# A change to a kernel

A Trainium2 kernel in raw Bass. Each change is traced through the code before it is run; then its result is given, and at the end why.

## The inputs

From the reference program:

~~~python
D_MODEL = 1024
BATCH = 1
SEQ = 512
DEPTH = 2
DEC_BATCH = 8
DEC_SEQ = 1
PAST_LEN = 256
PAGE_SIZE = 128
N_A = DEPTH // 2
N_B = DEPTH - N_A
HEAD_DIM = 64
N_HEADS = D_MODEL // (2 * HEAD_DIM)
QK_DIM = N_HEADS * 2 * HEAD_DIM
V_DIM = N_HEADS * 2 * HEAD_DIM
D_FF = ((8 * D_MODEL // 3 + 255) // 256) * 256
CONV_WIDTH = 31
ROPE_THETA = 10000.0
Q_BLOCK = 128
EPS = 1e-6
LAMBDA_STD = 0.1
kernel_name = "yoco_conformer_diffattn_step"
_drawn_inputs = setup_inputs
def setup_inputs(seed: int = 0) -> dict:
    key = jax.random.key(seed)
    ks = jax.random.split(key, 32)
    n_pages = PAST_LEN // PAGE_SIZE
    n_pool = (DEC_BATCH * n_pages * 5) // 4
    f32 = jnp.float32
    nrm = lambda k, shape, s: jax.random.normal(k, shape, f32) * s
    gain = lambda k, shape: 1.0 + 0.02 * jax.random.normal(k, shape, f32)
    page_table = jax.random.permutation(ks[5], n_pool)[:DEC_BATCH * n_pages]
    page_table = page_table.reshape(DEC_BATCH, n_pages).astype(jnp.int32)
    return {
        "x_prompt": nrm(ks[0], (BATCH, SEQ, D_MODEL), 1.0),
        "x_sample": nrm(ks[1], (DEC_BATCH, DEC_SEQ, D_MODEL), 1.0),
        "state_conv": nrm(ks[2], (N_A, DEC_BATCH, CONV_WIDTH - 1, D_MODEL), 0.5),
        "cache_k": nrm(ks[3], (n_pool, PAGE_SIZE, N_HEADS, 2 * HEAD_DIM), 1.0),
        "cache_v": nrm(ks[4], (n_pool, PAGE_SIZE, N_HEADS, 2 * HEAD_DIM), 1.0),
        "page_table": page_table,
        "norm_ffn": gain(ks[6], (DEPTH, 2, D_MODEL)),
        "ffn_w_in": nrm(ks[7], (DEPTH, 2, D_MODEL, 2 * D_FF), D_MODEL ** -0.5),
        "ffn_w_out": nrm(ks[8], (DEPTH, 2, D_FF, D_MODEL), D_FF ** -0.5),
        "norm_mix": gain(ks[9], (DEPTH, D_MODEL)),
        "conv_w_in": nrm(ks[10], (N_A, D_MODEL, 2 * D_MODEL), D_MODEL ** -0.5),
        "conv_b_in": nrm(ks[11], (N_A, 2 * D_MODEL), 0.02),
        "conv_dw": nrm(ks[12], (N_A, CONV_WIDTH, D_MODEL), CONV_WIDTH ** -0.5),
        "conv_dw_b": nrm(ks[13], (N_A, D_MODEL), 0.02),
        "conv_ln_g": gain(ks[14], (N_A, D_MODEL)),
        "conv_ln_b": nrm(ks[15], (N_A, D_MODEL), 0.02),
        "conv_w_out": nrm(ks[16], (N_A, D_MODEL, D_MODEL), D_MODEL ** -0.5),
        "conv_b_out": nrm(ks[17], (N_A, D_MODEL), 0.02),
        "kv_norm": gain(ks[18], (D_MODEL,)),
        "w_kv": nrm(ks[19], (D_MODEL, QK_DIM + V_DIM), D_MODEL ** -0.5),
        "w_q": nrm(ks[20], (N_B, D_MODEL, QK_DIM), D_MODEL ** -0.5),
        "lambda_q1": nrm(ks[21], (N_B, HEAD_DIM), LAMBDA_STD),
        "lambda_k1": nrm(ks[22], (N_B, HEAD_DIM), LAMBDA_STD),
        "lambda_q2": nrm(ks[23], (N_B, HEAD_DIM), LAMBDA_STD),
        "lambda_k2": nrm(ks[24], (N_B, HEAD_DIM), LAMBDA_STD),
        "subln_g": gain(ks[25], (N_B, 2 * HEAD_DIM)),
        "w_o": nrm(ks[26], (N_B, V_DIM, D_MODEL), V_DIM ** -0.5),
        "norm_final": gain(ks[27], (D_MODEL,)),
    }
def setup_inputs(seed=0):
    import zlib
    import numpy as np
    out = dict(_drawn_inputs(seed))
    spreads = {}
    factors = {'norm_ffn': 3.76,
     'norm_mix': 2.667,
     'conv_b_in': 2.754,
     'conv_ln_g': 3.259,
     'conv_ln_b': 2.867,
     'kv_norm': 2.906,
     'lambda_q1': 4.077,
     'lambda_k1': 6.874,
     'subln_g': 41.346,
     'norm_final': 9.702,
     'conv_b_out': 5.392}
    for name, (base, spread) in spreads.items():
        noise = np.random.default_rng([zlib.crc32(name.encode()), seed]).standard_normal(out[name].shape)
        drawn = base * np.exp(spread * noise) if base else spread * noise
        out[name] = __import__('jax').numpy.asarray(drawn.astype(out[name].dtype))
    for name, factor in factors.items():
        out[name] = (out[name] * factor).astype(out[name].dtype)
    return out
~~~

## The kernel

This version passes the check below. Parts that the changes do not touch are left out, as marked.

~~~python
import math
from contextlib import ExitStack
import numpy as np
import concourse.bass as bass
from concourse import mybir
from concourse.alu_op_type import AluOpType as ALU
F32 = mybir.dt.float32
F32R = mybir.dt.float32r
BF16 = mybir.dt.bfloat16
I32 = mybir.dt.int32
ACT = mybir.ActivationFunctionType
AX = mybir.AxisListType
P = 128
D = 1024
KD = D // P
SEQ = 512
NS = 8
T = SEQ + NS
HALF = T // 2
FF = 2816
KF = FF // P
HEADS = 8
HD = 64
# ... lines 24 to 26 left out
NPG = PAST // PAGE
NPOOL = NS * NPG * 5 // 4
EPS = 1e-6
# ... lines 30 to 37 stand in the diff
GW = 2 * P
NEG = -1.0e30
LOG_EXP_SET = 6
VEC = {}
_at = 0
for _name, _n in (("ffn", 4 * KD), ("mix", 2 * KD), ("kv", KD), ("final", KD), ("b_in", 2 * KD),
# ... lines 44 to 58 left out
    def __init__(self, kind, tiles, chunks, weights, f=0, part=0):
        self.kind, self.tiles, self.chunks, self.weights, self.f, self.part = kind, tiles, chunks, weights, f, part
        self.groups = PARTS[part] // 2 if kind == "up" else chunks // 4
        self.items = ITEMS * self.groups if kind == "up" else chunks
        self.final = kind in ("conv_out", "o") or kind == "down" and part == len(PARTS) - 1
        self.chunk0 = self.unit0 = self.pair0 = self.h0 = self.group0 = self.set = self.next = self.prev = None
def plan(w_in, w_out, c_in, c_out, w_kv, w_q, w_o):
    def blocks(w, part):
        v = w.rearrange("(j b p) (a c) -> a b p j c", b=2, p=P, a=2)
        at = PART_AT[part] * P
# ... lines 69 to 76 left out
    def square(w):
        v = w.rearrange("(k p) (m c) -> p m k c", p=P, c=P)
        return lambda c: v[:, c, :, :]
    def ffn(f):
        made = []
        for part, n in enumerate(PARTS):
# ... lines 83 to 89 left out
    for ph in phases:
        ph.chunk0, ph.unit0, ph.pair0, ph.h0, ph.group0 = item, unit, pairs, h, group
# ... lines 92 to 101 left out
        if ph.kind in ("conv_in", "k", "q") or ph.kind == "up" and ph.part == 0:
            ph.set = sets
            sets += 1
        elif ph.kind in ("v", "up"):
# ... lines 106 to 109 left out
def trunk(nc, xT, vec_d, cst_d, rope_d, lam_d, stateT, state, cache_k, cache_v, pages, w_in, w_out, c_in, c_out,
# ... lines 111 to 114 left out
    for ph in phases:
        KIND.setdefault(ph.kind, []).append(ph)
    last_phase = phases[-1]
    with ExitStack() as ctx:
        def sb(name, shape, dt=F32):
            return ctx.enter_context(nc.sbuf_tensor(name, shape, dt))
        def sem(name):
            return ctx.enter_context(nc.semaphore(name))
        cursor = [-(-nc.sbuf_base // 32) * 32]
        top = cursor[0]
        def place(name, shape, dt=F32, at=None):
            size = int(np.prod(shape[1:])) * (2 if dt == BF16 else 4)
            if at is None:
                at = cursor[0]
# ... lines 129 to 132 left out
        xg_hi = place("xg_hi", [P, KD, T], F32R)
# ... lines 134 to 142 left out
        sq = place("sq", [P, 2, T])
# ... lines 144 to 172 left out
        XG, HH, HL = where["xg_hi"][0], where["h_hi"][0], where["h_lo"][0]
        room = MIX * T * 4
        def over(base, size, items):
            made, at = [], base
            for name, shape in items:
                made.append(place(name, shape, at=at))
                at = where[name][1]
            assert at <= base + size, (items, at - base - size)
            return made
# ... lines 182 to 201 left out
        class Room:
            def __init__(self, name, combos_at, raw_at, up_at, hi_at, lo_at):
                def put(what, shape, offset, dt=F32):
                    return place(f"{what}_{name}", shape, dt, at=XG + offset)
                self.x_hi = put("xs_hi", [P, PAIRS, 7, HALF], combos_at, F32R)
                self.x_lo = put("xs_lo", [P, PAIRS, 7, HALF], combos_at + PAIRS * 7 * HALF * 4, F32R)
# ... lines 208 to 210 left out
                self.h_lo = put("hs_lo", [P, KD, T], lo_at, F32R)
        low = Room("low", 0, 79040, 103616, 62400, 108160)
        high = Room("high", 66560, 0, 24576, 33280, 49920)
# ... lines 214 to 220 stand in the diff
            (n, [P, HD]) for n in ("own", "dec_o", "dec_sq", "dec_n")] + [("z_dec", [P, NS, HEADS, 2])])
        at_dec = [place("at_dec0", [P, NS * HD], at=where["acc"][0]), place("at_dec1", [P, NS * HD], at=where["sq"][0] + T * 4)]
        K_SLOTS = [page[:, i, :] for i in range(4)]
        V_FIRST = [page[:, 4, :], page[:, 5, :], spare[:, 0, :], spare[:, 1, :], page_4[:, :]]
        V_ALL = K_SLOTS + V_FIRST
        BATCH = NS // 2
        ps_all = ctx.enter_context(nc.psum_tensor("ps_all", [P, 8, 512], F32))
# ... lines 228 to 234 stand in the diff
        s1_added, s2_added, s3_added, s4_added = ([sem(f"s{k}_added{i}") for i in range(2)] for k in range(1, 5))
        p1_copied, taken, gate_made, h_made = sem("p1_copied"), sem("taken"), sem("gate_made"), sem("h_made")
        x_copied, x_summed, x_made = sem("x_copied"), sem("x_summed"), sem("x_made")
        in_past = sem("in_past")
        hi_made = sem("hi_made")
        weights_ready = sem("weights_ready")
# ... lines 241 to 245 left out
        xg_hi_made = sem("xg_hi_made")
        xg_ready = sem("xg_ready")
        squared = sem("squared")
        summed = sem("summed")
# ... lines 250 to 253 left out
        rstd_made = sem("rstd_made")
# ... lines 255 to 319 left out
        block = ctx.enter_context(nc.Block())
        class Item:
            def __init__(self, ph, c):
                self.ph, self.c = ph, c
                self.group, self.i = (ph.group0 + c // ITEMS, c % ITEMS) if ph.kind == "up" else (None, None)
        items = [Item(ph, c) for ph in phases for c in range(ph.items)]
# ... lines 326 to 331 stand in the diff
        filled = [0] * 10
        need = [0] * 10
        landed = {}
        for ph in phases:
# ... lines 336 to 348 stand in the diff
                landed[ph.chunk0 + c] = (s, filled[s])
                of_phase.append((s, need[s], ph.weights(c), None, None))
                need[s] = ph.chunk0 + c + 1
            raw_loads.append(of_phase)
        def raw_of(ph, s, width=KD * P):
            return raw[:, s, 0:width] if s < 4 else rooms[ph.f].raw[:, s - 4, 0:width]
        def adds_of(ph, g):
            second = in_second(ph, g)
            return 16 * sum(1 for it in items if it.i == 0 and it.group <= ph.group0 + g
                            and in_second(it.ph, it.group - it.ph.group0) == second)
        def bank_of(g, i):
            return (0, 2, 4, 6, 2, 0, 4)[i] if g % 2 == 0 else (6, 2, 4, 0, 2, 6, 4)[i]
        def sums_of(ph, g, i):
            return ITEMS * (ph.group0 + g) + TAKEN_BY[i]
# ... lines 363 to 370 stand in the diff
            return vec[:, at:at + 1]
        def at(tensor, m):
            return tensor[:, m, :]
        def gain(s, k):
            name, i = (("ffn", 0), ("mix", 0), ("ffn", 1), ("kv", 0), ("ffn", 2), ("mix", 1), ("ffn", 3))[s]
            return col(name, KD * i + k)
        SET_AFTER = {("down", 0): 1, ("conv_out", 0): 2, ("down", 1): 3, ("down", 2): 5, ("o", 0): 6, ("down", 3): None}
        READY_BEFORE = {}
        COPIED_BEFORE = {}
# ... lines 380 to 384 left out
        SUMS_BEFORE = {("down", 0): KD, ("conv_out", 0): 2 * KD, ("down", 1): 3 * KD, ("down", 2): 4 * KD,
# ... lines 386 to 408 left out
        def v_slot(i):
# ... lines 410 to 415 left out
            first = slot - len(K_SLOTS)
# ... lines 417 to 421 left out
        def fresh(ph):
            return ph.kind in ("conv_in", "k", "q") or ph.kind == "up" and ph.part == 0 and ph.f != 2
# ... lines 424 to 429 left out
        def _(sp):
            def load(ph, n):
                s, after, source, g, block = raw_loads[phases.index(ph)][n]
                if after:
                    sp.wait_ge(weights_ready, after)
                if ph.kind == "up":
                    sp.dma_start(block_of(ph, g, block).rearrange("p (k c) -> p k c", c=GW), source).then_inc(raw_full[s], 16)
                else:
                    sp.dma_start(raw_of(ph, s, ph.tiles * P).rearrange("p (k c) -> p k c", c=P), source).then_inc(raw_full[s], 16)
# ... lines 439 to 454 left out
            def load_v_page(i):
                slot, before = v_slot(i)
                if slot < len(K_SLOTS) and before is None:
                    sp.wait_ge(kprod_done, NS * NPG)
                if before is not None:
                    sp.wait_ge(v_page_used, before + 1)
                sp.dma_start(V_ALL[slot], page_of(i, cache_v)).then_inc(v_page_full[slot], 16)
            first = phases[0]
# ... lines 463 to 475 stand in the diff
                n = len(raw_loads[phases.index(ph)])
                if ph.kind == "o":
                    for c in range(4):
                        load(ph, c)
                    sp.wait_ge(chunk_used, ph.chunk0)
# ... lines 481 to 494 left out
                else:
                    if ph.kind == "up" and ph.part == 0 and ph.f == 1:
                        sp.wait_ge(h_ready, ph.h0)
                    if ph.kind == "up" and ph.part == 0 and ph.f == 3:
                        sp.wait_ge(chunk_used, ph.prev.chunk0 + 1)
                    for c in range(5 if ph is first else 0, n):
                        if ph.kind == "up" and ph.part == 0 and ph.f == 2 and c == 5:
                            sp.wait_ge(chunk_used, ph.chunk0)
# ... lines 503 to 512 left out
        def _(pe):
            pe.wait_ge(const_done, 3)
            def chunk(ph, c, between=(), tiles=None, halves=(0, 1)):
# ... lines 516 to 519 left out
                if c < 2 and ph.prev.kind == "up":
                    last = ph.prev.groups - 1
                    pe.wait_ge(taken, sums_of(ph.prev, last, 4 if c else 5 if last % 2 == 0 else 3))
# ... lines 523 to 546 left out
                elif ph is last_phase and c == KD - 1:
                    mm.then_inc(half_used, 1)
            def product(ph, g, i, q, pairs=range(PAIRS)):
                n, room = ph.chunk0 + ITEMS * g + i, rooms[ph.f]
                bank, ring = bank_of(g, i) + q, n % RING
                if pairs[0] == 0 and q == 0:
                    pe.wait_ge(weights_ready, n + 1)
# ... lines 554 to 565 stand in the diff
                    if g == 0 and ph.part == 0:
                        pe.wait_ge(xg_ready, READY_BEFORE[ph.set] + j + 1 + (SEGMENT_OF[i] if j == PAIRS - 1 else 0))
                    hi, lo = room.x_hi[:, j, STEPS_OF[i], :], room.x_lo[:, j, STEPS_OF[i], :]
                    for k, (w, m) in enumerate(((w_hi, hi), (w_hi, lo), (w_lo, hi))):
                        mm = nc.tensor.matmul(ps_all[:, bank, 0:HALF], w[:, ring, j * GW + q * P:j * GW + (q + 1) * P], m,
# ... lines 571 to 594 left out
            def layer_norm(made):
# ... lines 596 to 599 left out
                pe.wait_ge(rstd_made, made)
                for m in range(LN_DIRECT):
                    pe.wait_ge(squared, 2 * KD + m + 1)
# ... lines 603 to 605 left out
            def variance(sums, free, stat):
                if not free:
                    pe.wait_ge(const_done, 3)
                pe.wait_ge(summed, sums)
                if free:
                    pe.wait_ge(*free)
                for s in range(2):
                    mm = nc.tensor.matmul(stat[:, s, :], ones_d[:, :], acc[:, s * HALF:(s + 1) * HALF], start=True, stop=True)
                mm.then_inc(var_done, 1)
            def last_variance(sums, half):
                cols = slice(half * HALF, (half + 1) * HALF)
                pe.wait_ge(rstd_made, made)
                pe.wait_ge(summed, sums - 1)
                nc.tensor.matmul(ps_stat[:, half, :], ones_d[:, :], acc[:, cols], start=True, stop=False)
                pe.wait_ge(half_squared, half + 1)
                nc.tensor.matmul(ps_stat[:, half, :], ones_d[:, :], sq[:, 1, cols], start=False, stop=True).then_inc(half_var, 1)
# ... lines 622 to 766 left out
            sums = 0
            made = 0
            for ph in phases:
# ... lines 770 to 778 left out
                def up():
                    for g in range(ph.groups):
# ... lines 781 to 789 left out
                                    product(ph, g, i, q, late)
                        else:
                            for i in range(2):
# ... lines 793 to 800 stand in the diff
                                product(ph, g, i, q)
                def down_ramp():
                    early, late = range(ph.tiles - 2), range(ph.tiles - 2, ph.tiles)
                    for tiles in (early, late):
                        for c in range(2):
                            chunk(ph, c, tiles=tiles)
                def plain():
                    for c in range(ph.chunks):
                        if ph is last_phase and c == KD - 1:
# ... lines 810 to 846 left out
        def _(act):
            def round_hi(n):
                item = items[n]
                ph, width = item.ph, (item.ph.tiles if item.ph.kind != "up" else KD) * P
                if item.i is None:
                    s, full = landed[n]
                    src = raw_of(ph, s, width)
                    act.wait_ge(raw_full[s], full)
                else:
                    g, second = item.group - ph.group0, in_second(ph, item.group - ph.group0)
                    src = block_of(ph, g, BLOCK_OF[item.i])
                    if item.i in (0, 1, 5):
                        s, full = landed[item.group, BLOCK_OF[item.i]]
                        act.wait_ge(raw_full[s], full)
                    else:
                        act.wait_ge({2: s3_added, 3: s2_added, 4: s1_added, 6: s4_added}[item.i][second], adds_of(ph, g))
                if n >= RING:
                    act.wait_ge(chunk_used, n - RING + 1)
                nc.scalar.activation(w_hi[:, n % RING, 0:width], src, ACT.Copy).then_inc(hi_made, 1)
            def step(n):
                if n + 2 < len(items):
                    round_hi(n + 2)
            def ahead(ph, g, c):
                step(ph.chunk0 + 4 * g + c)
            def copy_x(s, m):
                stage, apart = stage_of(s, m // 2), 2 if s == 0 else 1
                if m % 2 == 0 and m >= 2 * apart:
                    act.wait_ge(xg_ready, READY_BEFORE[s] + m // 2 - apart + 1)
                to = stage[:, B11:B11 + 2, :] if m % 2 == 0 else stage[:, B21:B21 + 2, :]
                nc.scalar.activation(to, halves(x[:, m, :]), ACT.Copy, scale=gain(s, m)).then_inc(x_copied, 1)
            def combos_hi(s, j, first, end, sums, copies):
                act.wait_ge(x_copied, COPIED_BEFORE[s] + 2 * j + copies)
                if sums:
                    act.wait_ge(x_summed, 2 * COPIED_BEFORE[s] + 4 * j + sums)
# ... lines 881 to 896 stand in the diff
                    combos_hi(s, j, *SEGMENTS[4], 4, 2)
            roots = [0]
            def load_log_exp():
                nc.scalar.add_instruction(mybir.InstLoadActFuncSet(name=nc.get_next_instruction_name(), act_func_set_id=LOG_EXP_SET))
            def root(stat, load=True):
                roots[0] += 1
                if load:
# ... lines 904 to 907 left out
                nc.scalar.activation(rstd[:, :], rstd[:, :], ACT.Exp, scale=-0.5).then_inc(rooted, 1)
            def first_square(m):
                if m >= 3:
                    act.wait_ge(summed, m - 1)
                nc.scalar.activation(sq[:, m % 2, :] if m else acc[:, :], x[:, m, :], ACT.Square).then_inc(squared, 1)
# ... lines 913 to 931 left out
            def first_work(i):
# ... lines 933 to 935 left out
                elif i == 2:
                    act.wait_ge(inputs, N_IN)
                    nc.scalar.activation(ident_b[:, :], cst[:, C_ID:C_ID + P], ACT.Copy).then_inc(mask_made, 1)
                    nc.scalar.activation(mask_b[:, :], cst[:, C_MASK:C_MASK + P], ACT.Copy).then_inc(mask_made, 1)
# ... lines 940 to 942 left out
            def up(ph):
                def copy_p1(g):
                    act.wait_ge(chunk_used, ph.chunk0 + ITEMS * g + 1)
                    act.wait_ge(gate_made, 2 * (ph.group0 + g))
                    if g == 0 and ph.part:
                        act.wait_ge(x_made, KD * (len(PARTS) * ph.f + ph.part))
# ... lines 949 to 952 left out
                    nc.scalar.activation(t_gate[:, :, HALF:T], ps_all[:, b:b + 2, 0:HALF], ACT.Copy).then_inc(p1_copied, 1)
                def silu(g, cols=slice(0, T), made=2):
                    act.wait_ge(gate_made, 2 * (ph.group0 + g) + (1 if cols.start == 0 and made == 1 else 2))
                    nc.scalar.activation(t_act[:, :, cols], t_act[:, :, cols], ACT.Silu).then_inc(act_done, made)
                def hidden_hi(g, cols=slice(0, T), made=2):
                    act.wait_ge(h_made, 2 * (ph.group0 + g) + (1 if cols.start == 0 and made == 1 else 2))
                    if ph.f == 2 and ph.part == 0 and g == 0:
                        act.wait_ge(kv_out, N_KV_OUT)
                    nc.scalar.activation(rooms[ph.f].h_hi[:, 2 * g:2 * g + 2, cols], t_out[:, :, cols], ACT.Copy
                                         ).then_inc(h_hi_made, made)
                first, second, last = slice(0, HALF), slice(HALF, T), ph.groups - 1
                for g in range(ph.groups):
                    for i in range(ITEMS):
                        step(ph.chunk0 + ITEMS * g + i)
                        if ph is phases[0] and g == 0:
                            first_work(i)
                        if g and i == 1:
# ... lines 970 to 976 stand in the diff
                        elif g == last and i == 6:
                            hidden_hi(g, first, 1)
# ... lines 979 to 982 left out
            def last_root():
                for half in range(2):
                    cols = slice(half * HALF, (half + 1) * HALF)
                    act.wait_ge(half_added, half + 1)
                    nc.scalar.activation(sq[:, 1, cols], x[:, KD - 1, cols], ACT.Square).then_inc(half_squared, 1)
# ... lines 988 to 990 left out
                    nc.scalar.activation(rstd[:, cols], rstd[:, cols], ACT.Exp, scale=-0.5).then_inc(half_rooted, 1)
            def residual(ph):
                if not ph.final:
                    for c in range(ph.chunks):
                        step(ph.chunk0 + c)
                    return
                key = (ph.kind, ph.f)
                sums, s = SUMS_BEFORE[key], SET_AFTER[key]
                if ph is last_phase:
                    load_log_exp()
                for m in range(KD):
                    final = m == KD - 1
                    if final and ph is last_phase:
# ... lines 1004 to 1022 stand in the diff
                    nc.scalar.activation(t_act[:, q, :], t_gate[:, q, :], ACT.Sigmoid, bias=col("b_in", KD + 2 * g + q)
                                         ).then_inc(act_done, 1)
                def diagonals(m, slot, first, count):
                    v, _, _ = shares(m)
                    for i in range(first, first + count):
                        nc.scalar.activation(diagonal(slot, i), cst[:, C_ID:C_ID + P], ACT.Copy,
                                             scale=col("dw", KD * (v + i) + m)).then_inc(diag_made, 1)
                def body(g):
                    for q in range(2):
                        m = 2 * g + q
                        following = None if m == KD - 1 else (g + q, 1 - q)
# ... lines 1034 to 1058 left out
                act.wait_ge(summed, 2 * KD)
                for m in range(KD):
                    act.wait_ge(centred, m + 1)
                    nc.scalar.activation(ln_sq[m], conv[:, m, :], ACT.Square).then_inc(squared, 1)
                act.dma_start(conv_d, tail[:, :, :]).then_inc(out_done, 16)
                root(ps_stat)
                for m in range(KD):
# ... lines 1066 to 1069 left out
                    nc.scalar.activation(h_hi[:, MIX + m, :], t_act[:, m % 2, :], ACT.Copy).then_inc(h_hi_made, 1)
            def swap(r, u):
                act.wait_ge(drained, u + 1)
                for b in range(4):
                    to, of = b * (HD // 2), (b ^ 1) * (HD // 2)
                    act.dma_start(t_out[to:to + HD // 2, r % 2, :], t_gate[of:of + HD // 2, r % 2, :]).then_inc(swapped[r % 2], 16)
# ... lines 1076 to 1108 left out
            def attention():
# ... lines 1110 to 1132 left out
                def set_diagonals(s):
# ... lines 1134 to 1138 left out
                    for c, ident in ((0, cst[:, C_ID:C_ID + P]), (1, ident_l[:, :])):
                        nc.scalar.activation(at_n[:, s % 2, c * P:(c + 1) * P], ident, ACT.Copy,
                                             scale=lsum[:, s // 4 % 2, s % 4, 1 - c:2 - c]).then_inc(diagonals_set, 1)
# ... lines 1142 to 1196 left out
        def _(dve):
# ... lines 1198 to 1202 left out
            made = [0]
# ... lines 1204 to 1213 left out
            def step(n):
                if n + 2 < len(items):
                    split_lo(n + 2)
            def ahead(ph, g, c):
                step(ph.chunk0 + 4 * g + c)
            def combine_x(s, j, what):
                dve.wait_ge(x_copied, COPIED_BEFORE[s] + 2 * j + (1 if what == N1 else 2))
                st, done = stage_of(s, j), 2 * COPIED_BEFORE[s] + 4 * j
# ... lines 1222 to 1237 left out
            def pair_sums(s, m):
                j = m // 2
                if m % 2 == 0:
                    combine_x(s, j, N1)
                else:
                    for what in (T3, N2, T4):
                        combine_x(s, j, what)
            def pair_before_lo(s, m):
                if m and m % 2 == 0:
                    combos_lo(s, m // 2 - 1, 0, 7, m // 2)
            def pair_lo(s, m):
                j = m // 2
                if j < PAIRS - 1:
                    return
                if m % 2 == 0:
                    combos_lo(s, j, *SEGMENTS[0], PAIRS)
                else:
                    for i in range(1, len(SEGMENTS)):
                        combos_lo(s, j, *SEGMENTS[i], PAIRS + i)
            def x_lo(s, m):
                dve.wait_ge(xg_hi_made, READY_BEFORE[s] + m + 1)
                nc.vector.scalar_tensor_tensor(at(xg_lo, m), at(x, m), gain(s, m), at(xg_hi, m), ALU.mult, ALU.subtract
                                               ).then_inc(xg_ready, 1)
            def rms(stat):
                made[0] += 1
                dve.wait_ge(rooted, made[0])
                link(nc.vector.scalar_tensor_tensor(halves(acc[:, :]), stat, EPS, halves(rstd[:, :]), ALU.add, ALU.mult))
                link(nc.vector.scalar_tensor_tensor(acc[:, :], acc[:, :], -0.5, rstd[:, :], ALU.mult, ALU.mult))
                nc.vector.scalar_tensor_tensor(rstd[:, :], acc[:, :], 1.5, rstd[:, :], ALU.add, ALU.mult).then_inc(rstd_made, 1)
                dve.wait_ge(rstd_made, made[0])
# ... lines 1268 to 1308 left out
            def past_taps(m):
# ... lines 1310 to 1312 left out
                to = state_sum[:, m, :]
                nc.vector.tensor_reduce(to, weighed[:, :, :].rearrange("p j b -> p b j"), AX.X, ALU.add).then_inc(state_added, 1)
                dve.wait_ge(state_added, m + 1)
                nc.vector.tensor_scalar(to, to, col("dw_b", m), None, ALU.add).then_inc(state_ready, 1)
            def up(ph):
                room = rooms[ph.f]
                first, second = slice(0, HALF), slice(HALF, T)
                def add(g, k, out, a, i, last=None):
                    if last is not None:
                        dve.wait_ge(chunk_used, ph.chunk0 + ITEMS * g + last + 1)
                    b = bank_of(g, i)
                    nc.vector.tensor_tensor(out, a, ps_all[:, b:b + 2, 0:HALF], ALU.add).then_inc(taken, 1)
                def gate_first(g):
                    dve.wait_ge(p1_copied, ph.group0 + g + 1)
                    add(g, 1, t_gate[:, :, first], t_gate[:, :, second], 1, 1)
                def thirds(g):
                    add(g, 2, t_gate[:, :, second], t_gate[:, :, second], 3, 3)
                    dve.wait_ge(taken, sums_of(ph, g, 3))
                    add(g, 3, room.up[:, :, first], t_gate[:, :, second], 2)
                def up_second(g):
                    add(g, 4, t_gate[:, :, second], t_gate[:, :, second], 4, 4)
                    dve.wait_ge(taken, sums_of(ph, g, 2))
# ... lines 1335 to 1337 left out
                def gate_second(g):
                    dve.wait_ge(taken, sums_of(ph, g, 4))
                    add(g, 7, t_gate[:, :, second], t_gate[:, :, second], 6, 6)
                def gate(g, cols=slice(0, T), made=2):
                    dve.wait_ge(taken, sums_of(ph, g, 1 if cols.start == 0 and made == 1 else 6))
                    nc.vector.tensor_tensor(t_act[:, :, cols], t_gate[:, :, cols],
                                            rstd[:, cols].unsqueeze(1).broadcast_to([P, 2, cols.stop - cols.start]), ALU.mult
                                            ).then_inc(gate_made, made)
                def hidden(g, cols=slice(0, T), made=2):
                    dve.wait_ge(act_done, ph.pair0 + 2 * g + (1 if cols.start == 0 and made == 1 else 2))
                    dve.wait_ge(h_hi_made, ph.h0 + 2 * g)
                    dve.wait_ge(taken, sums_of(ph, g, 5))
                    nc.vector.scalar_tensor_tensor(t_out[:, :, cols], room.up[:, :, cols], -1.0, t_act[:, :, cols], ALU.mult, ALU.mult
                                                   ).then_inc(h_made, made)
                def hidden_lo(g, cols=slice(0, T), made=2):
                    dve.wait_ge(h_hi_made, ph.h0 + 2 * g + (1 if cols.start == 0 and made == 1 else 2))
                    nc.vector.tensor_tensor(room.h_lo[:, 2 * g:2 * g + 2, cols], t_out[:, :, cols],
                                            room.h_hi[:, 2 * g:2 * g + 2, cols], ALU.subtract).then_inc(h_ready, made)
                last = ph.groups - 1
                for g in range(ph.groups):
# ... lines 1358 to 1372 left out
                    if ph.f == 2 and ph.part == 0 and g == 0:
# ... lines 1374 to 1378 left out
                    step(n + 3)
                    if opening:
                        lambda_sum()
# ... lines 1382 to 1395 stand in the diff
                    else:
                        up_first(g)
                gate_second(last)
# ... lines 1399 to 1401 left out
            def last_half(ph, half):
                cols = slice(half * HALF, (half + 1) * HALF)
                if half:
                    dve.wait_ge(chunk_used, ph.chunk0 + ph.chunks)
# ... lines 1406 to 1416 left out
                for m in range(KD):
                    nc.vector.scalar_tensor_tensor(x[:, m, cols], x[:, m, cols], col("final", m), r, ALU.mult, ALU.mult
                                                   ).then_inc(final_done[half], 1)
            def residual(ph):
                key = (ph.kind, ph.f)
                s = SET_AFTER[key]
                for m in range(KD):
                    n = ph.chunk0 + m
                    if ph is last_phase and m == KD - 1:
# ... lines 1426 to 1434 stand in the diff
                        scaled(tm, m % 2).then_inc(drained, 1)
                        dve.wait_ge(drained, ph.unit0 + m + 1)
# ... lines 1437 to 1442 left out
                    if ph.f == 0 and ph.kind == "down" and ph.part < 2 and m < 4:
                        past_taps(4 * ph.part + m)
# ... lines 1445 to 1464 stand in the diff
                    if j == MID_DVE:
                        between()
# ... lines 1467 to 1483 left out
            def conv_in(ph):
                link(nc.vector.memset(glu[:, :, 0:CW - 1], 0.0))
                def gate(g, q):
                    dve.wait_ge(chunk_used, ph.chunk0 + 4 * g + 2 * q + 1)
                    scaled(t_gate[:, q, :], 0).then_inc(drained, 1)
                    ahead(ph, g, 2 * q)
                def body(g):
                    for q in range(2):
                        n, m, p = ph.chunk0 + 4 * g + 2 * q, 2 * g + q, ph.pair0 + 2 * g + q
                        following = None if m == KD - 1 else (g + q, 1 - q)
# ... lines 1494 to 1526 left out
                for i in range(1, KD - LN_DIRECT):
                    dve.wait_ge(squared, 2 * KD + LN_DIRECT + i + 1)
# ... lines 1529 to 1585 left out
            def attention(ph, sine):
# ... lines 1587 to 1621 left out
                def take_weights(n):
# ... lines 1623 to 1625 left out
                    half, step = HD // 2, HD + HEADS
                    for g in range(NPG):
                        first = (n * BATCH * step - n * HD, n * HD)
                        to = at_dec[g][:, first[0]:first[0] + BATCH * step].rearrange("p (b c) -> p b c", c=step)
# ... lines 1630 to 1735 left out
        def _(pool):
# ... lines 1737 to 1739 left out
            sums, squares = [KD], [KD]
            def add_tile(m, src):
                if m == 0:
                    i = nc.gpsimd.tensor_copy(acc[:, :], src)
                else:
                    pool.wait_ge(summed, sums[0])
                    i = nc.gpsimd.tensor_tensor(acc[:, :], acc[:, :], src, ALU.add)
                i.then_inc(summed, 1)
                sums[0] += 1
            def add_squares(ph):
                for m in range(KD - 1):
# ... lines 1751 to 1753 left out
                    pool.wait_ge(squared, squares[0])
                    add_tile(m, sq[:, m % 2, :])
                squares[0] += 1
                sums[0] += 1
# ... lines 1758 to 1764 stand in the diff
                    add(ph, g, to, of, done)
            def add_more(ph, g):
                n, second = ph.chunk0 + ITEMS * g, in_second(ph, g)
                pool.wait_ge(weights_ready, n + 1)
                pool.wait_ge(s3_added[second], adds_of(ph, g))
                pool.wait_ge(s1_added[second], adds_of(ph, g))
                add(ph, g, W11, S1, s2_added)
# ... lines 1772 to 1798 left out
            def load_for(ph):
                if ph.kind in ("k", "q"):
                    pool.wait_ge(chunk_used, ph.chunk0)
# ... lines 1802 to 1922 left out
~~~

## The check

Each version is built for the chip and then run in the instruction-level simulator with its race detector on. The run must end, and the outputs must be finite and agree with the reference within bounds. A version can fail by a data race, a semaphore race, a deadlock, NaN or inf, wrong values, a read of memory that it has not written, or a refusal by the build. The simulator fills memory that was never written with NaN and refuses most reads of bytes that still belong to an earlier tile.

## Change 1, to the kernel above

~~~diff
--- before.py
+++ after.py
@@ -30,8 +30,8 @@
 SCALE = HD ** -0.5
 LAM_INIT = 0.8 - 0.6 * math.exp(-0.3 * 1)
 MIX = KF - KD
-PARTS = (8, 8, 6)
-PART_AT = (0, 8, 16)
+PARTS = (6, 8, 8)
+PART_AT = (0, 6, 14)
 RING = 3
 PAIRS = KD // 2
 ITEMS = 7
@@ -214,7 +214,7 @@
         rooms = (low, low, high, low)
         stage, = over(where["t_act"][0], 4 * T * 4, [("stage", [P, 8, HALF])])
         stage_2, = over(XG + 108160, KD * T * 4, [("stage_2", [P, 8, HALF])])
-        w12_first, = over(XG + 62464, KD * P * 4, [("w12_first", [P, KD * P])])
+        first_places = over(XG + 54144, 3 * KD * P * 4, [(f"first_block{i}", [P, KD * P]) for i in range(3)])
         def stage_of(s, j):
             return stage_2 if s == 0 and j % 2 else stage
         own, dec_o, dec_sq, dec_n, z_dec = over(where["sq"][0], T * 4, [
@@ -228,7 +228,7 @@
         unit = [ps_all[:, 2 * s:2 * s + 2, 0:HALF] for s in range(2)]
         ps_stat = ps_all[:, 4:6, 0:HALF]
         ps_rot = ps_all[:, 6:8, 0:HALF]
-        ps_stat_up = ps_all[:, 0:2, 0:HALF]
+        ps_stat_up = ps_all[:, 6:8, 0:HALF]
         def halves(ap):
             return ap.rearrange("p (a b) -> p a b", a=2)
         raw_full = [sem(f"raw_full{s}") for s in range(10)]
@@ -326,6 +326,7 @@
         def in_second(ph, g):
             return (g + (ph.f == 2 and ph.part == 0)) % 2 == 0
         W11, S1, W22, S3, W12 = range(5)
+        APART = {S1: 0, S3: 1, W12: 2}
         BLOCK_OF = (W11, W12, S3, W11, S1, W22, W12)
         FREED_BY = {S3: 2, S1: 4, W22: 5, W11: 6, W12: 6}
         raw_loads = []
@@ -336,13 +337,17 @@
             of_phase = []
             for g in range(ph.groups if ph.kind == "up" else 0):
                 first_in = ph.group0 + g == 0 or ph.kind == "up" and ph.f == 2 and ph.part == 0 and g == 0
-                for blk in (W11, W12, S3, S1, W22) if first_in else (S3, S1, W22, W11, W12):
+                for blk in (W11, W12, S1, W22, S3) if first_in else (S3, S1, W22, W11, W12):
                     s = blk + 5 * in_second(ph, g)
+                    if ph.f == 2 and ph.part == 0 and g == 0 and blk in APART:
+                        s += 5
+                    after = 0 if ph.f == 2 and ph.part == 0 and g == 0 and blk in APART else need[s]
                     filled[s] += 16
                     landed[ph.group0 + g, blk] = (s, filled[s])
                     a, b = {W11: (0, 0), W12: (0, 1), W22: (1, 1), S1: (1, 0), S3: (1, 0)}[blk]
-                    of_phase.append((s, need[s], ph.weights(g, a, b), g, blk))
-                    need[s] = ph.chunk0 + ITEMS * g + FREED_BY[blk] + 1
+                    of_phase.append((s, after, ph.weights(g, a, b), g, blk))
+                    if after or not (ph.f == 2 and ph.part == 0 and g == 0):
+                        need[s] = ph.chunk0 + ITEMS * g + FREED_BY[blk] + 1
             for c in range(ph.chunks):
                 s = c % 4
                 filled[s] += 16
@@ -363,8 +368,8 @@
         def ffn_of(s):
             return {0: 0, 2: 1, 4: 2, 6: 3}[s]
         def block_of(ph, g, block):
-            if ph.f == 2 and ph.part == 0 and g == 0 and block == W12:
-                return w12_first[:, :]
+            if ph.f == 2 and ph.part == 0 and g == 0 and block in APART:
+                return first_places[APART[block]][:, :]
             return raw_of(ph, block + 5 * in_second(ph, g))
         def col(name, i):
             at = VEC[name] + i
@@ -463,13 +468,11 @@
             sp.dma_start(vec[:, :], vec_d).then_inc(vec_in, 16)
             for i in range(PAIRS):
                 sp.dma_start(x[:, 2 * i:2 * i + 2, :], xT[:, 2 * i:2 * i + 2, :]).then_inc(x_in[i], 16)
-                if i < 3:
-                    load(first, i)
+                load(first, i)
+            load(first, 4)
             sp.dma_start(cst[:, :], cst_d).then_inc(inputs, 16)
             sp.dma_start(lam_row[0:1, :, :], lam_d).then_inc(inputs, 16)
             sp.dma_start(pages_s[0:1, :], pages).then_inc(inputs, 16)
-            load(first, 3)
-            load(first, 4)
             for m in range(4):
                 load_past(m)
             for ph in phases:
@@ -554,12 +557,12 @@
                     if i < 2 and not g:
                         if ph.unit0:
                             pe.wait_ge(drained, ph.unit0 - 1 + i)
+                    elif i == 0 and g == 1 and fresh(ph):
+                        pe.wait_ge(rstd_made, made + 1)
                     elif i < 4 and g:
                         pe.wait_ge(taken, sums_of(ph, g - 1, (5, 4, 6, 5)[i]) if i else sums_of(ph, g - 1, 3))
                     elif i == 5:
                         pe.wait_ge(p1_copied, ph.group0 + g + 1)
-                        if g == 0 and fresh(ph):
-                            pe.wait_ge(rstd_made, made + 1)
                     elif i in (4, 6):
                         pe.wait_ge(taken, sums_of(ph, g, 1 if i == 4 else 2))
                 for j in pairs:
@@ -793,8 +796,8 @@
                                 for q in range(2):
                                     product(ph, g, i, q)
                         for i in range(2, ITEMS):
-                            if i == 3 and g == 0 and fresh(ph):
-                                variance(sums, (p1_copied, ph.group0 + 1), ps_stat_up)
+                            if i == 5 and g == 0 and fresh(ph):
+                                variance(sums, (taken, sums_of(ph, g, 3)), ps_stat_up)
                             elif i == 3 and g == 0 and ph.part == 0:
                                 pe.wait_ge(v_copied, KD)
                             for q in range(2):
@@ -881,16 +884,16 @@
                 nc.scalar.activation(rooms[ffn_of(s)].x_hi[:, j, first:end, :], stage_of(s, j)[:, first:end, :], ACT.Copy
                                      ).then_inc(xg_hi_made, 1)
             def pair_hi(s, m):
+                copy_x(s, m)
+                pair_combos(s, m)
+            def pair_combos(s, m):
                 j = m // 2
                 if j < PAIRS - 1:
-                    copy_x(s, m)
                     if m % 2:
                         combos_hi(s, j, 0, 7, 4, 2)
                 elif m % 2 == 0:
-                    copy_x(s, m)
                     combos_hi(s, j, *SEGMENTS[0], 0, 1)
                 else:
-                    copy_x(s, m)
                     combos_hi(s, j, *SEGMENTS[1], 0, 2)
                     combos_hi(s, j, *SEGMENTS[2], 2, 2)
                     combos_hi(s, j, *SEGMENTS[3], 3, 2)
@@ -970,7 +973,7 @@
                             silu(g - 1)
                         elif g and i == 2:
                             hidden_hi(g - 1)
-                        elif not g and i == 3 and fresh(ph):
+                        elif not g and i == 5 and fresh(ph):
                             root(ps_stat_up)
                         elif g == last and i == 4:
                             silu(g, first, 1)
@@ -1004,19 +1007,35 @@
                         act.wait_ge(summed, sums + m - 1)
                         last_root()
                         continue
-                    step(ph.chunk0 + m)
-                    act.wait_ge(summed, sums + m - 1)
+                    if m == 0:
+                        step(ph.chunk0)
                     if ph.kind == "down":
                         act.wait_ge(x_made, KD * (len(PARTS) * ph.f + ph.part) + m + 1)
                     else:
                         act.wait_ge(drained, ph.unit0 + m + 1)
+                    def square():
+                        act.wait_ge(summed, sums + m - 1)
+                        nc.scalar.activation(sq[:, m % 2, :], at(x, m), ACT.Square).then_inc(squared, 1)
+                    def following():
+                        if m < KD - 1:
+                            step(ph.chunk0 + m + 1)
                     if s in (2, 6):
                         if m == 0 and s == 2:
                             act.wait_ge(out_done, 16 * 2)
-                        pair_hi(s, m)
-                    elif s is not None:
-                        nc.scalar.activation(at(xg_hi, m), at(x, m), ACT.Copy, scale=gain(s, m)).then_inc(xg_hi_made, 1)
-                    nc.scalar.activation(sq[:, m % 2, :], at(x, m), ACT.Square).then_inc(squared, 1)
+                        if m % 2 == 0:
+                            square()
+                            following()
+                            pair_hi(s, m)
+                        else:
+                            copy_x(s, m)
+                            following()
+                            pair_combos(s, m)
+                            square()
+                    else:
+                        if s is not None:
+                            nc.scalar.activation(at(xg_hi, m), at(x, m), ACT.Copy, scale=gain(s, m)).then_inc(xg_hi_made, 1)
+                        square()
+                        following()
             def conv_in(ph):
                 def sigmoid(g, q):
                     act.wait_ge(drained, ph.unit0 + 4 * g + 2 * q + 1)
@@ -1382,14 +1401,14 @@
                     if g == last:
                         gate(g, first, 1)
                     step(n + 4)
-                    if g == 0 and fresh(ph):
-                        rms(ps_stat_up)
                     thirds(g)
                     step(n + 5)
                     up_second(g)
                     if g == last:
                         up_first(g)
                         hidden(g, first, 1)
+                    if g == 0 and fresh(ph):
+                        rms(ps_stat_up)
                     step(n + 6)
                     if g == last:
                         hidden_lo(g, first, 1)
@@ -1426,9 +1445,8 @@
                         last_half(ph, 0)
                         last_half(ph, 1)
                         continue
-                    step(n)
-                    if s in (2, 6):
-                        pair_before_lo(s, m)
+                    if m == 0 or not ph.final:
+                        step(n)
                     dve.wait_ge(chunk_used, n + 1)
                     xm, tm = at(x, m), t_gate[:, m % 2, :]
                     if ph.kind == "down":
@@ -1445,20 +1463,24 @@
                     if not ph.final:
                         continue
                     if s in (2, 6):
-                        pair_sums(s, m)
+                        pair_before_lo(s, m)
+                        if m % 2:
+                            pair_sums(s, m)
+                        if m < KD - 1:
+                            step(n + 1)
+                        if m % 2 == 0:
+                            pair_sums(s, m)
+                        pair_lo(s, m)
+                    else:
+                        if s is not None:
+                            x_lo(s, m)
+                        if m < KD - 1:
+                            step(n + 1)
                     if m == KD - 1:
-                        if s in (2, 6):
-                            pair_lo(s, m)
-                        elif s is not None:
-                            x_lo(s, m)
                         sums = SUMS_BEFORE[key] + KD
                         dve.wait_ge(squared, SQUARES_BEFORE[key] + KD)
                         dve.wait_ge(summed, sums - 1)
                         nc.vector.tensor_tensor(acc[:, :], acc[:, :], sq[:, m % 2, :], ALU.add).then_inc(summed, 1)
-                    elif s in (2, 6):
-                        pair_lo(s, m)
-                    elif s is not None:
-                        x_lo(s, m)
             def taps(m, q, between):
                 chains = (conv[:, m, 0:SEQ], conv_b[:, :])
                 for j in range(shares(m)[0]):
@@ -1758,7 +1780,7 @@
             def add(ph, g, to, of, done):
                 pool.dma_start(block_of(ph, g, to), block_of(ph, g, of), accum_op=ALU.add).then_inc(done[in_second(ph, g)], 16)
             def add_pairs(ph, g):
-                for to, of, done in ((S3, W11, s3_added), (S1, W22, s1_added)):
+                for to, of, done in ((S1, W22, s1_added), (S3, W11, s3_added)):
                     for b in (to, of):
                         s, full = landed[ph.group0 + g, b]
                         pool.wait_ge(raw_full[s], full)
~~~

### Trace

1. The diff in order.
- `PARTS`/`PART_AT`: (6,8,8) at (0,6,14).
- `w12_first` becomes three `first_block` places at XG+54144.
- `ps_stat_up`: banks 0-1 become banks 6-7.
- `APART` and the load planner: S1, S3 and W12 of the first group of f=2, part 0 get `s += 5`, `after = 0` and no `need` update; the first-group load order changes.
- `block_of`: uses the new places.
- SP prologue: loads 3 and 4 are issued earlier.
- PE: the `rstd_made` wait moves from item 5 of g=0 to item 0 of g=1; `variance` moves to i==5.
- ACT: `pair_hi` is split; `root` moves to i==5; `residual` reorders square, copy and step.
- DVE: `rms` moves behind `up_second`; `residual` reorders step, sums and lo.
- Pool: S1 is added before S3.

2. Parts. Groups are 3, 4, 4, so 3+4+4 = 11 pairs = 22 tiles, and 6+8+8 = 22 = KF. Offsets 0, 6, 14 cover 0..21. The largest part is still 8 tiles, so h_hi and h_lo keep their size. Closed.

3. Places. T*4 = 2080 bytes. The three blocks occupy 54144..58240, 58240..62336 and 62336..66432. In the high room, h_lo starts at 49920; group 0 writes 49920..54080, group 1 writes 54080..58240. Does hidden_lo(0) hit a block? It ends at 54080, below 54144. `hidden_lo(1)` belongs to a later group, whose products follow the rounding of all seven items of group 0 through `weights_ready`. The high combos begin at 66560. Whether K/V work in XG+33280..62400 is still alive when these loads land rests on the lines 182 to 201, left out; nothing is concluded from them.

4. Stat banks. `bank_of(0,i)` = 0,2,4,6,2,0,4. Does the stat matmul meet item 3 in banks 6-7? `variance(sums, (taken, sums_of(ph, g, 3)), ps_stat_up)` waits for DVE's read of item 3. Items 4, 5 and 6 use banks 2, 0 and 4. Item 0 of g=1 uses bank 6 and waits `rstd_made, made + 1`; rms reads `stat` before that increment. The PSUM page's bank rule is kept.

5. Deadlock around rms. PE: item 4, variance (needs taken of item 3, from `thirds(0)`), item 5, item 6 (needs taken of item 2, also from thirds), then item 7. ACT: step 5 rounds item 7 and needs `chunk_used` 5, which is items 0..4; then root needs `var_done`. DVE: thirds, split of item 7, up_second (item 4 used), then rms needs `rooted`. Each is met by work issued ahead of its own wait. Gate(0) needs taken of item 6, so it follows rms. No cycle.

6. SP prologue. Loads 0..4 go out once each, and the later loop starts at 5. `need` is 0 for them. `cst` only moves behind them, and its users wait `inputs`, directly or through another engine's signal. Closed.

7. Residual steps. For m=0 ACT does step(chunk0), then `following` supplies step m+1, for m=6 step 7. DVE issues step(n+1) in the same places, so the eight steps match. Round n+3 needs `chunk_used` n+1, already implied by x_made or drained. For odd m: ACT copy_x, step, pair_combos; DVE pair_sums needs that copy, posts `x_summed`, then splits with `hi_made` from the step. For even m: ACT square, step, copy; DVE runs pair_before_lo (needs combos_hi of m-1), step, then N1. No cycle. In the last phase the m=7 step was a no-op.

8. Pool order. `add_more` waits both s3_added and s1_added, so W11 += S1 still follows both pairs. ACT item 2 waits s3_added and item 4 waits s1_added. Only latency changes.

9. Semaphores of f=2, part 0. `in_second(ph,0)` = (0+1)%2==0 is False, so plain slots are 0..4. With `s += 5`: S1 has slot 6, S3 slot 8, W12 slot 9. W11 keeps 0 and W22 keeps 2. For g=1, (1+1)%2==0 is True: W11 5, S1 6, W22 7, S3 8, W12 9. So `raw_full[6]`, `raw_full[8]` and `raw_full[9]` are each incremented for two successive groups, though the bytes differ.

10. What orders the two loads on `raw_full[8]`? Let F be its total after f=1. Group 0's S3 has landed value F+16, group 1's F+32. The planner says `if after or not (...)`, with after=0, so `need[8]` is not updated by group 0; it keeps the value of f=1, satisfied long before. SP issues c=4 (group 0 S3, slot 8), then at c==5 `sp.wait_ge(chunk_used, ph.chunk0)`, then group 1's S3 on the same slot 8. Does that wait imply that c=4 landed? `chunk_used` at ph.chunk0 means PE has ended the last v chunk, which needs only v weights. The rounding of item 2, the first rounding to need S3, comes with step(ph.chunk0) inside the up phase. No printed edge joins the landing of group 0's S3 to it.

11. Does the queue order them? Both are HWDGE loads of the SP queue. The Trainium skill's page "DMA: Bandwidth & Descriptors" states that completion is not FIFO per issuing engine, and that two DMAs in flight on one semaphore let a wait for the first pass on the second's early increments, with stale bytes read. Pool's `pool.wait_ge(raw_full[s], full)` with s=8, full=F+16 can be met by increments of group 1's S3. Only the full F+32 would name both.

12. The others. S1 on slot 6: group 0 is c=2, group 1 is c=6, and need[6] is the old one; pool's wait at F+16 has the same ambiguity. W12 on slot 9: group 0 is c=1, group 1 is c=9; ACT's `act.wait_ge(raw_full[s], full)` for item 1 is open likewise. Before the change group 0 counted on slots 1, 3 and 4, distinct from group 1's 5..9, and W12's private place still used slot 4's semaphore. The collision is new.

13. Weighing. The stat move, the step reordering and the places inside h_lo are ordered by printed waits. The fault is two unordered increments on `raw_full[6]`, `[8]` and `[9]` with a wait for the lower value. The pair on slot 8 is the tightest, since only the `chunk_used` wait lies between the issues. The planned order exists on every schedule, so a detector would report it even if the timing delivers right data. What remains open is the unseen use of XG+54144, a possible data race, ranked below. The forecast is a semaphore race.

Verdict before the run: it fails with a semaphore race (chance of passing: 20 in 100).

### Result

The version deadlocked.

~~~text
DeadlockException: Deadlock detected!
simulate(): machine quiescent with 15 timeline(s) still parked — deadlock:
  Core 0: PE waits for ACT, ACT waits for PE.
  Core 0: PE is stuck at I-1504 (EventSemaphore, just before kernel.py:573): v_copied (Sem154) is 0 and must be >= 8. ACT I-19299 (Activation, kernel.py:1115) would add 1, but comes 874 instructions after I-18011, where ACT is stuck; 7 more
~~~

## Trying a fix

No step of the trace found this. The message says that PE waits for `v_copied` (Sem154) to reach 8 while it is 0, and that ACT, which would add to it at I-19299, is itself stuck at I-18011, 874 instructions earlier, waiting for PE. The text is cut after "7 more". In PE's `up()`, `i == 3 and g == 0 and ph.part == 0` is an `elif` behind the test for `variance`. Before the change that test also had `i == 3`, so every fresh phase took `variance` and only f=2 reached `pe.wait_ge(v_copied, KD)`. The change moved the test to `i == 5`. Item 3 of f=0 now falls into the wait, long before the v phase. ACT's rounding soon needs `chunk_used`, which PE no longer posts. The repair tried here excludes fresh phases from the wait itself and leaves it at item 3 for f=2. Among the printed `elif` chains beside the moved tests, none repeats the slip.

~~~diff
--- before.py
+++ after.py
@@ -799,5 +799,5 @@
                             if i == 5 and g == 0 and fresh(ph):
                                 variance(sums, (taken, sums_of(ph, g, 3)), ps_stat_up)
-                            elif i == 3 and g == 0 and ph.part == 0:
+                            elif i == 3 and g == 0 and ph.part == 0 and not fresh(ph):
                                 pe.wait_ge(v_copied, KD)
                             for q in range(2):
~~~

With `not fresh(ph)`, the `v_copied` wait again belongs to f=2 alone, as before the change, and `variance` stays at item 5. The edit adds no count and no space. The run stopped before f=2, so it did not test the three separate blocks there: two groups share `raw_full[6]`, `[8]` and `[9]`, and no printed edge orders the second load behind the first. A semaphore race there weighs heavily against a pass. Chance of passing: 36 in 100.

The patched version failed with a semaphore race.

~~~text
SemaphoreRace: Pool (I-25149) waits for semaphore $106 raw_full6 >= 208, which can be met by SP (I-553) (incremented it to 208) and also by SP (I-561) (incremented it to 224): on hardware the wait may pass after either.
~~~

### A second try, on top of the first

The run shows the first fault gone: the deadlock on `v_copied` is over, and the race that steps 9 to 13 foresaw now shows. Pool at I-25149 waits for `raw_full6` >= 208. SP's I-553 brings it to 208 and I-561 to 224. By the loader's lines these are S1 of groups 0 and 1 of f=2, part 0. With `s += 5` both use slot 6, and group 0 leaves `need[6]` alone, so group 1's load waits for nothing that follows the first landing. S3 on slot 8 and W12 on slot 9 share the slip. A repair must put each second load behind either Pool's or ACT's wait, or the landing that this wait counts. SP can wait for the three landings at `c == 5`, where it already stops. That needs no new semaphore, keeps group 0's early loads and avoids making SP wait for their rounding.

~~~diff
--- before.py
+++ after.py
@@ -504,4 +504,7 @@
                         if ph.kind == "up" and ph.part == 0 and ph.f == 2 and c == 5:
                             sp.wait_ge(chunk_used, ph.chunk0)
+                            for apart_block in APART:
+                                apart_slot, apart_full = landed[ph.group0, apart_block]
+                                sp.wait_ge(raw_full[apart_slot], apart_full)
                         load(ph, c)
                     if ph.kind == "up" and ph.part == 1 and ph.f == 0:
~~~

All five loads of group 0 are issued before `c == 5`, so the three waits can be met and close no cycle. Afterwards every further increment of `raw_full[6]`, `[8]` and `[9]` follows the full count of group 0, which makes the waits of Pool and ACT safe. Group 2's W22 and W11 still wait for group 0's use through `need`. Open are earlier uses of XG+54144 and left-out lines late in the kernel; a pass is likelier than not. Chance of passing: 66 in 100.

The patched version passed the check.

The run confirms both patches together under the check; the patched version was not run on a chip. The last one cures the race: group 1's loads now follow the full count of group 0's. It gives up an overlap, since group 1's five loads wait for group 0's S1, S3 and W12 to land. The message named only `raw_full6`, so no run tested the waits on slots 8 and 9 alone.

## Why change 1 failed

A semaphore wait whose only increments lie behind the waiter is never met; that rule comes from the code. The Trainium skill's page "Debugging Trainium Hangs" lists unsatisfiable semaphore waits as a cause of hangs, so a chip would hang too.

The second fault has its own rule. An increment that a wait did not count is safe when it is ordered after the wait, or after the increments that the wait counted. Two loads from one queue give neither order, because a DMA's packets may be spread over several engines. Before the change, separate slots kept the two groups' counts apart.

The trace in hindsight. Step 5 went wrong. It listed PE's work from item 4 on and closed with "No cycle." Step 1 noted only that "`variance` moves to i==5". No step visited the printed `elif i == 3 and g == 0 and ph.part == 0:`, whose reach depended on the condition in front of it. Putting f = 0, g = 0, i = 3 through both branches and reading `fresh` would have shown the wait in the first phase.

Step 13 repeats the error where it counts the stat move among the things "ordered by printed waits". Its forecast of a semaphore race named a real fault, but not the one that is met first.

Steps 9 to 12 recount correctly, and the first try's run bore them out for slot 6. Slots 8 and 9 stand on the same lines, though no message named them. Step 13's "would report it even if" was too strong for this version: a fault in f = 2 cannot be met before a certain hang in f = 0. The second try's "A repair must" is too strict: separate semaphores for group 0's three blocks would also keep the uncounted increments away from these waits.

To carry over. When the condition of an `if` is changed, put each case that it no longer takes through the branches behind it, for every phase, and ask of any wait now reached whether its increments can come before that point.
